# A change to a kernel

A Trainium2 kernel in raw Bass. Each change is traced through the code before it is run; then its result is given, and at the end why.

## The inputs

From the reference program:

~~~python
D_MODEL = 2048
BATCH = 1
SEQ = 256
DEPTH = 1
N_MIXERS = 4
N_META = 16
D_FF = 5632
DEEPNORM_ALPHA = (2 * DEPTH) ** 0.25
DEEPNORM_BETA = (8 * DEPTH) ** -0.25
LN_EPS = 1e-5
RWKV_HEAD_DIM = 64
RWKV_HEADS = D_MODEL // RWKV_HEAD_DIM
RWKV_DECAY_LORA = max(32, int(round(1.8 * D_MODEL ** 0.5 / 32)) * 32)
RWKV_AAA_LORA = max(32, int(round(1.8 * D_MODEL ** 0.5 / 32)) * 32)
RWKV_GATE_LORA = max(32, int(round(0.6 * D_MODEL ** 0.8 / 32)) * 32)
RWKV_GN_EPS = 64e-5
RG_BLOCKS = 16
D_RNN = ((4 * D_MODEL // 3) // (RG_BLOCKS * 8)) * RG_BLOCKS * 8
RG_BLOCK_DIM = D_RNN // RG_BLOCKS
RG_C = 8.0
CONV_W = 4
FOX_HEAD_DIM = 128
FOX_HEADS = D_MODEL // FOX_HEAD_DIM
FOX_BLOCK = 128
ML_HEADS = 8
ML_QK = D_MODEL // 2
ML_V = D_MODEL
ML_DQK = ML_QK // ML_HEADS
ML_DV = ML_V // ML_HEADS
ML_CHUNK = 64
ML_EPS = 1e-6
kernel_name = 'hybrid_interleaved_rwkv7_rglru_fox_mlstm'
~~~

The reference program's inputs, by name, type and shape:

~~~text
x: float32 [1, 256, 2048]
meta_tokens: float32 [16, 2048]
ln_g: float32 [1, 3, 2048]
ln_b: float32 [1, 3, 2048]
ffn_in: float32 [1, 2, 2048, 11264]
ffn_out: float32 [1, 2, 5632, 2048]
rwkv_mix: float32 [6, 2048]
rwkv_w_rkv: float32 [3, 2048, 2048]
rwkv_w0: float32 [2048]
rwkv_w1: float32 [2048, 96]
rwkv_w2: float32 [96, 2048]
rwkv_a0: float32 [2048]
rwkv_a1: float32 [2048, 96]
rwkv_a2: float32 [96, 2048]
rwkv_g1: float32 [2048, 256]
rwkv_g2: float32 [256, 2048]
rwkv_k_k: float32 [2048]
rwkv_k_a: float32 [2048]
rwkv_r_k: float32 [32, 64]
rwkv_gn_g: float32 [2048]
rwkv_gn_b: float32 [2048]
rwkv_w_o: float32 [2048, 2048]
rg_w_in: float32 [2048, 5376]
rg_conv_w: float32 [4, 2688]
rg_conv_b: float32 [2688]
rg_w_a: float32 [16, 168, 168]
rg_b_a: float32 [2688]
rg_w_x: float32 [16, 168, 168]
rg_b_x: float32 [2688]
rg_lambda: float32 [2688]
rg_w_o: float32 [2688, 2048]
fox_w_in: float32 [2048, 6160]
fox_b_f: float32 [16]
fox_w_o: float32 [2048, 2048]
ml_w_in: float32 [2048, 6160]
ml_b_if: float32 [2, 8]
ml_norm_g: float32 [2048]
ml_w_o: float32 [2048, 2048]
~~~

## The kernel

This version passes the check below. Parts that the changes do not touch are left out, as marked.

~~~python
from contextlib import ExitStack
from math import exp
import numpy as np
import concourse.bass as bass
from concourse import mybir
F32 = mybir.dt.float32
F32R = mybir.dt.float32r
ALU = mybir.AluOpType
ACT = mybir.ActivationFunctionType
P = 128
D = 2048
D_FF = 5632
SEQ = 256
N_META = 16
L = SEQ + N_META
KD = D // P
KF = D_FF // P
HEAD = 64
# ... lines 19 to 29 left out
KB = 4
# ... lines 31 to 35 left out
NVEC = 19
# ... lines 37 to 60 left out
    def __init__(self, weight, column, step, width=WIDE):
        self.weight, self.column, self.step, self.width = weight, column, step, width
# ... lines 63 to 70 left out
    count = {"staged": 0, "pairs": 0, "added": 0, "projected": 0}
    for ph in phases:
        ph.block0, ph.uses0 = block, list(uses)
        ph.staged0, ph.pairs0 = count["staged"], count["pairs"]
        ph.added0, ph.projected0 = count["added"], count["projected"]
        ph.blocks = ph.nb * len(ph.groups)
        ph.per_group = [len(range(s, ph.nb, RING)) for s in range(RING)]
# ... lines 78 to 84 left out
        elif ph.kind in ("out", "w_o"):
# ... lines 86 to 89 left out
        ph.end = block
def wait(eng, sem, value):
    if not isinstance(value, int) or value > 0:
        eng.wait_ge(sem, value)
def rwkv_layer(nc, x, meta, w, vec, const, out):
    with ExitStack() as ctx:
        def sem(name):
            return ctx.enter_context(nc.semaphore(name))
        XBYTES = KD * L * 4
# ... lines 99 to 101 left out
        def sb(name, shape, dt=F32):
            n = int(np.prod(shape[1:])) * 4
            t = nc.alloc_sbuf_tensor_at(name, shape, dt, offset=fixed[0])
            fixed[0] += (n + 31) // 32 * 32
            return t
        X = sb("X", [P, KD, L])
        rings0 = fixed[0]
        RAW = sb("RAW", [P, RING, KB, WIDE])
        WH = sb("WH", [P, RING, KB, WIDE], F32R)
        WL = sb("WL", [P, RING, KB, WIDE], F32R)
        C = {k: sb("c_" + k, [P, n]) for k, n in CONST_COLUMNS.items()}
        PAR = sb("PAR", [P, NVEC, KD])
        HALF = sb("HALF", [P, 2, KD])
# ... lines 115 to 120 stand in the diff
            n = int(np.prod(shape[1:])) * 4
            assert offset + n <= ARENA, (name, offset, n)
            return nc.alloc_sbuf_tensor_at(name, shape, dt, offset=at0 + offset)
        XA = at("XA", [P, 2, KD, L], 0, F32R)
        H = at("H", [P, 2, KF, L], 2 * XBYTES, F32R)
        TOKS = at("TOKS", [P, 3, D], 2 * XBYTES)
        VROWS = at("VROWS", [P, 3, P], 2 * XBYTES + 12 * D)
        SQ = at("SQ", [P, KD, L], 2 * XBYTES)
        OUT = at("OUT", [P, 2, D], 2 * XBYTES)
        XS = at("XS", [P, 2, 2, KD, L], 0, F32R)
        KVR = at("KVR", [P, 3, KD, L], 4 * XBYTES)
        XX = KVR[:, 2]
        LORA1 = at("LORA1", [P, KD, 2 * LORA + GATE], 0)
        MIXED = KVR
        LH = at("LH", [P, 4, L], 7 * XBYTES)
        XT = at("XT", [P, 2, L], 7 * XBYTES + 16 * L)
        YA = at("YA", [P, 2, KD, SEQ], 0, F32R)
        PS = ctx.enter_context(nc.psum_tensor("PS", [P, 8, 512], F32))
# ... lines 139 to 150 left out
        LANES = (0, 1)
# ... lines 152 to 165 left out
        TR = lanes(tmp2, "TR", 3 * NCH, 2, CHUNK)
        AR = both(tmp2, "AR", *BD)
        GAK, GR = lanes(tmp2, "GAK", *BD), lanes(tmp2, "GR", NCH, 3, CHUNK)
        LW = tmp2("LW", 4, 2 * P)
        RHS, UU = lanes(tmp2, "RHS", 2, CHUNK), lanes(tmp2, "UU", 2, CHUNK)
        odd_bonus, odd_gate = lanes(tmp2, "BNodd", SEQ), lanes(tmp2, "GGodd", SEQ)
        BN = [[STAGE[:, q, 0:SEQ] for q in LANES], [t[:] for t in odd_bonus]]
        GG = [[HV[:, q, 0:SEQ] for q in LANES], [t[:] for t in odd_gate]]
        RN = LWD
        RGB = at("RGB", [P, 2, SEQ], 7 * XBYTES + 24 * L)
# ... lines 176 to 182 stand in the diff
        hv_made, h_hi_made, h_lo_made = sem("hv_made"), sem("h_hi_made"), sem("h_lo_made")
        x_hi_made, x_lo_made = sem("x_hi_made"), sem("x_lo_made")
        turned, params_copied, params_halved = sem("turned"), sem("params_copied"), sem("params_halved")
        ln_mean, ln_centred, ln_squared, ln_var = sem("ln_mean"), sem("ln_centred"), sem("ln_squared"), sem("ln_var")
        ln_eps_added, ln_rooted, ln_inverted = sem("ln_eps_added"), sem("ln_rooted"), sem("ln_inverted")
        ln_scaled, ln_shifted = sem("ln_scaled"), sem("ln_shifted")
        lora1_landed, lora_mixed, lora_summed, lora_taken = (
            sem("lora1_landed"), sem("lora_mixed"), sem("lora_summed"), sem("lora_taken"))
        xx_made, mix_made, mix_hi_made, mix_lo_made = sem("xx_made"), sem("mix_made"), sem("mix_hi_made"), sem("mix_lo_made")
        y_hi_made, y_lo_made = sem("y_hi_made"), sem("y_lo_made")
        out_turned, out_stored = sem("out_turned"), sem("out_stored")
        out_copied_act, out_copied_dve = sem("out_copied_act"), sem("out_copied_dve")
        ident_landed, turned_copied = sem("ident_landed"), [sem("turned_even_copied"), sem("turned_odd_copied")]
        params_turned = sem("params_turned")
        ALL, REAL = slice(0, L), slice(N_META, L)
# ... lines 198 to 212 left out
        MIX_W, MIX_A, MIX_G = 3, 4, 5
        wkv = w["rwkv_w_rkv"]
        in0, out0 = ffn(0, ALL)
# ... lines 216 to 218 left out
        w_o = square("w_o", w["rwkv_w_o"], lambda h, k: YA[:, h, k, :], REAL, lambda j: (y_lo_made, KB * (j + 1)))
# ... lines 220 to 230 left out
        def load_blocks(sp, ph, between=None):
            def body(t, first):
                for g, grp in enumerate(ph.groups):
                    for j in range(ph.nb):
# ... lines 235 to 237 left out
                        wait(sp, lo_made, block_of(ph, t, g, j) - 2)
                        rows = grp.weight[j * KB * P:(j + 1) * KB * P, :].rearrange("(k p) n -> p k n", p=P)
# ... lines 240 to 243 left out
        def split_hi(act, ph, t, g, j):
            slot, width = j % RING, ph.groups[g].width
            use = ph.uses0[slot] + (t * len(ph.groups) + g) * ph.per_group[slot] + j // RING
            act.wait_ge(raw_landed[slot], 16 * use + 16)
            wait(act, blocks_multiplied, block_of(ph, t, g, j) - 2)
            nc.scalar.activation(WH[:, slot, :, 0:width], RAW[:, slot, :, 0:width], ACT.Copy).then_inc(hi_made, 1)
        def split_lo(dve, ph, t, g, j):
            slot, width = j % RING, ph.groups[g].width
            dve.wait_ge(hi_made, block_of(ph, t, g, j) + 1)
            wait(dve, blocks_multiplied, block_of(ph, t, g, j) - 2)
            nc.vector.tensor_tensor(WL[:, slot, :, 0:width], RAW[:, slot, :, 0:width],
                                    WH[:, slot, :, 0:width].bitcast(F32), ALU.subtract).then_inc(lo_made, 1)
        def wait_for_banks(pe, ph, t, g):
# ... lines 257 to 259 left out
            if ph.kind == "in":
                if g == 0:
                    wait(pe, stage_filled, ph.staged0 + t)
                else:
                    wait(pe, hv_made, ph.pairs0 + t)
            elif ph.kind in ("out", "w_o"):
# ... lines 266 to 277 stand in the diff
                        for m in range(0, grp.width, P):
                            mw = min(P, grp.width - m)
                            o = PS[0:mw, 2 * g + m // P, 0:ph.n]
                            for k in range(KB):
                                kk = j * KB + k
                                hi, lo = WH[:, slot, k, m:m + mw], WL[:, slot, k, m:m + mw]
                                nc.tensor.matmul(o, hi, ph.rhs(0, kk), start=(kk == 0), stop=False)
                                nc.tensor.matmul(o, hi, ph.rhs(1, kk), start=False, stop=False)
                                mm = nc.tensor.matmul(o, lo, ph.rhs(0, kk), start=False,
                                                      stop=(kk == ph.nb * KB - 1))
                        mm.then_inc(blocks_multiplied, 1)
                    if ph.kind in ("out", "w_o") and (g or not first):
                        sum_residual(pe, ph, t if g else t - 1, 1 - g, start=first)
            loop(pe, ph, body)
        def sum_residual(pe, ph, t, g, start=False, stop=False):
            pe.wait_ge(residual_added, ph.added0 + 2 * t + g + 1)
            for i in range(2):
                mm = nc.tensor.matmul(PS[:, 4, 0:ph.n], C["ones_mean"][:], X[:, tile_at(4 * t + 2 * g + i), ph.tok],
# ... lines 296 to 299 left out
        def epilogue_act(act, ph, t, g):
# ... lines 301 to 317 left out
        def epilogue_dve(dve, ph, t, g):
            if ph.kind == "in" and g == 1:
# ... lines 320 to 322 left out
                nc.vector.tensor_tensor(HV[:, :, 0:ph.n], STAGE[:, :, 0:ph.n],
                                        PS[:, 2:4, 0:ph.n], ALU.mult).then_inc(hv_made, 1)
            elif ph.kind in ("out", "w_o"):
                dve.wait_ge(stage_filled, ph.staged0 + 2 * t + g + 1)
                xt = X[:, bass.ds(4 * t + 2 * g, 2), ph.tok]
                nc.vector.scalar_tensor_tensor(out=xt, in0=xt, scalar=ALPHA, in1=STAGE[:, :, 0:ph.n],
                                               op0=ALU.mult, op1=ALU.add).then_inc(residual_added, 1)
        def split_hidden(dve, ph, t):
            dve.wait_ge(h_hi_made, ph.pairs0 + t + 1)
            to = bass.ds(2 * t, 2)
            nc.vector.tensor_tensor(H[:, 1, to, ph.tok], HV[:, :, 0:ph.n], H[:, 0, to, ph.tok].bitcast(F32),
                                    ALU.subtract).then_inc(h_lo_made, 1)
        AHEAD = 3
        def with_epilogues(eng, ph, split, epilogue, late=None, side=None, ahead=0, after=None, close=True):
            last = len(ph.groups) - 1
            def body(t, first):
                for g in range(last + 1):
                    for j in range(ph.nb):
                        k = 4 * t + 2 * g + j // 2
                        mixes = side and ph.side is not None and j % 2
                        if mixes and eng is nc.vector:
                            mix_dve(eng, ph.side, k, j // 2)
                        if not (first and g == 0 and j < ahead):
                            split(eng, ph, t, g, j)
                        before = not first or g > 0
                        if j == 1 and before:
                            epilogue(eng, ph, t if g else t - 1, g - 1 if g else last)
                        if j == 2 and before and late and g == 0:
                            late(eng, ph, t - 1)
                        if after and not before:
                            if j == 1:
                                epilogue(eng, after, after.steps - 1, len(after.groups) - 1)
                            if j == 2 and after.kind == "in" and eng is nc.vector:
                                split_hidden(eng, after, after.steps - 1)
                        if mixes:
                            side(eng, ph.side, k, j // 2)
            loop(eng, ph, body)
            if close:
                epilogue(eng, ph, ph.steps - 1, last)
        def mix_tile(dve, to, vector, k):
            return nc.vector.scalar_tensor_tensor(out=to, in0=XX[:, k, :], scalar=PAR[:, V_MIX + vector, bass.ds(k, 1)],
                                                  in1=X[:, k, :], op0=ALU.mult, op1=ALU.add)
        def mix_dve(dve, v, k, half):
# ... lines 366 to 370 left out
            mix_tile(dve, XT[:, half], MIXES[v], k).then_inc(mix_made, 1)
        def mix_lo_dve(dve, v, k, half):
            dve.wait_ge(mix_hi_made, KD * v + k + 1)
            buf = (v + 1) % 2
            nc.vector.tensor_tensor(XS[:, buf, 1, k, :], XT[:, half], XS[:, buf, 0, k, :].bitcast(F32),
                                    ALU.subtract).then_inc(mix_lo_made, 1)
        def mix_act(act, v, k, half):
            act.wait_ge(mix_made, KD * v + k + 1)
# ... lines 379 to 384 stand in the diff
                                 start=(k == 0), stop=(k == KD - 1))
                nc.tensor.matmul(PS[0:LORA, 7, 0:L], LORA1[:, k, LORA:2 * LORA], MIXED[:, 1, k],
                                 start=(k == 0), stop=(k == KD - 1)).then_inc(lora_summed, 1)
            for k in range(KD):
                pe.wait_ge(lora_mixed, 2 * KD + k + 1)
                for m in range(2):
                    at_ = 2 * LORA + P * m
# ... lines 392 to 412 stand in the diff
        def lora_act(act):
            act.wait_ge(lora_summed, KD)
            nc.scalar.activation(LH[0:LORA, 0, :], PS[0:LORA, 6, 0:L], ACT.Tanh).then_inc(lora_taken, 1)
            nc.scalar.activation(LH[0:LORA, 1, :], PS[0:LORA, 7, 0:L], ACT.Copy).then_inc(lora_taken, 1)
            act.wait_ge(lora_summed, KD + 1)
            nc.scalar.activation(LH[:, 2:4, :], PS[:, 4:6, 0:L], ACT.Sigmoid).then_inc(lora_taken, 1)
        PARTS = 8
        PK = KD // PARTS
        def ln_pe(pe, n, ph):
            N = ph.n
            sum_residual(pe, ph, ph.steps - 1, 1, stop=True).then_inc(ln_mean, 1)
            for q in range(PARTS):
                pe.wait_ge(ln_squared, PARTS * n + q + 1)
                for k in range(q * PK, (q + 1) * PK):
                    mm = nc.tensor.matmul(PS[:, 5, 0:N], C["ones_mean"][:], SQ[:, k, 0:N],
                                          start=(k == 0), stop=(k == KD - 1))
            mm.then_inc(ln_var, 1)
        def ln_act(act, n, tok, between=None):
            N = tok.stop - tok.start
            for q in range(PARTS):
                act.wait_ge(ln_centred, PARTS * n + q + 1)
                nc.scalar.activation(SQ[:, q * PK:(q + 1) * PK, 0:N], X[:, q * PK:(q + 1) * PK, tok], ACT.Square)\
# ... lines 435 to 440 stand in the diff
            act.wait_ge(ln_scaled, KD * n + k + 1)
            nc.scalar.activation(X[:, k, tok], X[:, k, tok], ACT.Identity, bias=PAR[:, V_LN_B + n, k:k + 1])\
              .then_inc(ln_shifted, 1)
        def ln_dve(dve, n, tok, between=None):
            N = tok.stop - tok.start
            dve.wait_ge(ln_mean, n + 1)
            for q in range(PARTS):
                xq = X[:, q * PK:(q + 1) * PK, tok]
                nc.vector.tensor_tensor(xq, xq, PS[:, 4:5, 0:N].to_broadcast((P, PK, N)), ALU.subtract)\
# ... lines 450 to 453 left out
            nc.vector.tensor_scalar(RS[:, 0:N], PS[:, 5, 0:N], LN_EPS, None, ALU.add).then_inc(ln_eps_added, 1)
# ... lines 455 to 461 left out
        def x_hi_act(act, f, k, tok):
            nc.scalar.activation(XA[:, 0, k, tok], X[:, k, tok], ACT.Copy).then_inc(x_hi_made, 1)
        def x_lo_dve(dve, f, k, tok):
            dve.wait_ge(x_hi_made, KD * f + k + 1)
            nc.vector.tensor_tensor(XA[:, 1, k, tok], X[:, k, tok], XA[:, 0, k, tok].bitcast(F32), ALU.subtract)\
              .then_inc(x_lo_made, 1)
        OUT_BY_DVE = 5
        def out_copied(i):
            return (out_copied_dve, i + 1) if i < OUT_BY_DVE else (out_copied_act, i + 1 - OUT_BY_DVE)
        def out_piece(i):
            return OUT[:, i % 2, 4 * P * (i // 2):4 * P * (i // 2 + 1)]
# ... lines 473 to 485 stand in the diff
            turned_ready turned_taken gram_ready lt_masked gak_masked grb_masked grk_masked gram_taken
            ti_off ti_first tt_off tt_first z_ready z_masked t_ready ti_added tt_added
            rhs_ready rhs_copied u_ready u_copied y_ready s_ready s_made s_decayed y_taken
            gn_mean gn_centred gn_squared gn_var gn_eps gn_rooted gn_inverted gn_scaled
            bonus_ready bonus_scaled bonus_added blocks_cleared pads_cleared ones_set""".split()
        S = {n: sem(n) for n in names}
        NI = KD // 2
# ... lines 493 to 495 left out
        FLAT = PS[:].rearrange("p b n -> p (b n)")
# ... lines 497 to 515 left out
        def each_chunk(q, n, lhs, rhs, c0=0):
            for c in range(c0, NCH):
                at_ = 2048 * q + 2 * LP * n + P * c
                mm = nc.tensor.matmul(FLAT[:, at_:at_ + P], lhs(c), rhs(c), start=True, stop=True)
# ... lines 520 to 525 left out
        def count(i, q, step=0, steps=1):
            return 2 * steps * i + 2 * step + q + 1
# ... lines 528 to 533 left out
        def scan_sp(sp):
            def second_lora(i):
                cols = bass.ds(2 * P * i, 2 * P)
                sp.dma_start(LW[0:LORA, 0, :], w["rwkv_w2"][:, cols]).then_inc(S["lora_landed"], 16)
                sp.dma_start(LW[0:LORA, 1, :], w["rwkv_a2"][:, cols]).then_inc(S["lora_landed"], 16)
                sp.dma_start(LW[:, 2:4, :], w["rwkv_g2"].rearrange("(k p) n -> p k n", p=P)[:, :, cols])\
                  .then_inc(S["lora_landed"], 16)
            sp.wait_ge(blocks_multiplied, proj_r.end)
            second_lora(0)
            with sp.Fori(1, NI) as i:
                sp.wait_ge(S["zg_made"], count(i - 1, 1))
                second_lora(i)
        def scan_act(act):
            A = nc.scalar.activation
            def w_tanh(f, q):
                act.wait_ge(S["vectors_picked"], count(f, q))
                act.wait_ge(S["zw_made"], count(f, q))
                A(real(LWD[q]), bank(q, 3, L), ACT.Tanh, bias=PP[q][:, W0:W0 + 1], scale=0.5).then_inc(S["w_tanh"], 1)
            def a_tanh(f, q):
                act.wait_ge(S["za_made"], count(f, q))
                A(real(AA[q]), bank(q, 3, L), ACT.Tanh, bias=PP[q][:, A0:A0 + 1], scale=0.5).then_inc(S["a_tanh"], 1)
# ... lines 555 to 568 left out
            def v_double(f, q):
                for h in range(2):
                    rows = slice(HEAD * h, HEAD * (h + 1))
                    A(VBD[q][rows, 0, h, PAD:CHUNK], KVR[rows, 1, 2 * f + q, 0:N_META], ACT.Copy)\
                        .then_inc(S["v_doubled"], 1)
                    A(VBD[q][rows, 1:NCH, h, :], KVR[rows, 1, 2 * f + q, REAL].rearrange("p (c t) -> p c t", c=NY),
                      ACT.Copy).then_inc(S["v_doubled"], 1)
            def take_gram(i, q):
                act.wait_ge(S["lt_masked"], count(i, q))
                act.wait_ge(S["ti_off"], count(i, q))
                A(RAW_RB[q], product(q, 1)[:, 1:NCH, 1], ACT.Copy).then_inc(S["gram_taken"], 1)
                A(RAW_K[q], product(q, 2), ACT.Copy).then_inc(S["gram_taken"], 1)
# ... lines 581 to 587 left out
            def gn_square(j, q):
                act.wait_ge(S["gn_centred"], count(j, q))
                A(YQ[q], YC[q], ACT.Square).then_inc(S["gn_squared"], 1)
            def gn_root(j, q):
                act.wait_ge(S["gn_eps"], count(j, q))
                A(RG[q], RG[q], ACT.Sqrt).then_inc(S["gn_rooted"], 1)
            def middle(i, parity, first, last):
                def every(step, *arguments):
                    for q in LANES:
                        step(arguments[0], q, *arguments[1:])
# ... lines 598 to 613 left out
                for c in range(NCH):
                    for q in LANES:
                        act.wait_ge(S["rhs_ready"], count(i, q, c, NCH))
                        A(square_of(RHS[q]), bank(q, 0, P), ACT.Copy).then_inc(S["rhs_copied"], 1)
                    for q in LANES:
                        act.wait_ge(S["u_ready"], count(i, q, c, NCH))
                        A(square_of(UU[q]), bank(q, 0, P), ACT.Copy).then_inc(S["u_copied"], 1)
                    if c == 0 and not last:
                        every(norm_root, i + 1)
                    if c == 1 and not last:
                        if not first:
                            act.wait_ge(S["pair_done"], count(i - 1, 1))
# ... lines 626 to 628 left out
                for q in LANES:
                    act.wait_ge(S["y_ready"], count(i, q, NY - 1, NY))
                    if not first:
                        act.wait_ge(S["pair_done"], count(i - 1, q))
# ... lines 633 to 638 left out
            for step in (k_squared, v_double, w_tanh, a_tanh):
                for q in LANES:
                    step(0, q)
            for q in LANES:
                exps(0, q, 0)
            for q in LANES:
                norm_root(0, q)
# ... lines 646 to 654 stand in the diff
        def scan_pool(pool):
            PT = nc.gpsimd.tensor_tensor
            def k_double(f, q):
                pool.wait_ge(S["k2_made"], count(f, q))
                pool.wait_ge(S["ei_made"], count(f, q))
                for h in range(2):
                    rows = slice(HEAD * h, HEAD * (h + 1))
                    PT(KBD[q][rows, :, h, :], K2[q][rows], EI[q][rows], ALU.mult).then_inc(S["k_doubled"], 1)
                pool.wait_ge(S["k_doubled"], 2 * count(f, q))
            def make_r(f, q, parity):
                PT(AR[parity][q][:, 1:NCH, 1, :], pair_chunks(2, 2 * f + q), E[parity][q][:, 1:NCH, 1:CHUNK + 1],
                   ALU.mult).then_inc(S["rc_made"], 1)
            def make_b(f, q):
                pool.wait_ge(S["kk_made"], count(f, q))
                PT(real(TH[q]), real(KK[q]), real(AA[q]), ALU.mult).then_inc(S["b_plain"], 1)
            def a_double(f, q, parity):
                pool.wait_ge(S["ac_made"], count(f, q))
                PT(ABD[q][:], spread(AR[parity][q][:, :, 0, :]), masked("bd"), ALU.mult).then_inc(S["a_doubled"], 1)
            def put_out(j, q, parity):
                pool.wait_ge(S["bonus_added"], count(j, q))
                pool.wait_ge(S["gate_copied"], count(j, q))
                PT(KVR[:, 2, 2 * j + q, REAL], YC[q], GG[parity][q], ALU.mult).then_inc(S["pair_done"], 1)
            def mask_gram(i):
# ... lines 678 to 680 left out
                for q in LANES:
                    pool.wait_ge(S["gram_taken"], 2 * count(i, q))
                    PT(GR[q][:, 1:NCH, 1], RAW_RB[q], incl(), ALU.mult).then_inc(S["grb_masked"], 1)
                for q in LANES:
                    PT(GAK[q][:], spread(RAW_K[q][:, :, 0]), masked("bd_strict"), ALU.mult)\
                        .then_inc(S["gak_masked"], 1)
                    PT(GR[q][:, 1:NCH, 2], RAW_K[q][:, 1:NCH, 1], incl(), ALU.mult).then_inc(S["grk_masked"], 1)
            def middle(i, parity, first, last):
# ... lines 689 to 692 left out
                for c in range(1, NY):
                    for q in LANES:
                        end = E[parity][q][:, c, CHUNK:CHUNK + 1].rearrange("p (o t) -> p o t", o=1)
                        pool.wait_ge(S["s_made"], count(i, q, c - 1, NY))
                        PT(SW[q][:], SS[q][:], end.to_broadcast((P, 2, CHUNK)), ALU.mult).then_inc(S["s_decayed"], 1)
# ... lines 698 to 710 left out
            pool.wait_ge(const_landed, 16 * (len(CONST_COLUMNS) - 1))
# ... lines 712 to 735 left out
        def scan_pe(pe):
            M = nc.tensor.matmul
# ... lines 738 to 748 left out
            def make_zg(f, q):
                pe.wait_ge(S["norm_eps"], count(f, q))
                for k in range(2):
                    mm = M(bank(q, 3, SEQ), LW[:, 2 + k, P * q:P * (q + 1)], LH[:, 2 + k, REAL],
# ... lines 753 to 765 left out
            def turn(i, q, r):
# ... lines 767 to 770 left out
                for j, n in enumerate(TURNS[r]):
                    mm = nc.tensor.transpose(bank(q, 3, 512)[:, P * j:P * (j + 1)],
# ... lines 773 to 840 left out
            def chunks(i, parity, last):
                V, B, K = 0, NCH, 2 * NCH
                for c in range(NCH):
                    y = [bank(q, 2, NY * P)[:, P * (c - 1):P * c] for q in LANES]
                    for q in LANES:
# ... lines 846 to 849 left out
                        mm = M(bank(q, 0, P), matrix(GAK[q], c), matrix(TR[q], V + c), start=True, stop=(c == 0))
                        if c == 0:
                            mm.then_inc(S["rhs_ready"], 1)
# ... lines 853 to 880 left out
            def middle(i, parity, first, last):
                for q in LANES:
                    gram(i, q, parity, first)
                levels(i, first, last)
                chunks(i, parity, last)
            pe.wait_ge(lora_taken, 3)
            pe.wait_ge(projected, proj_r.projected0 + KD // 2)
            pe.wait_ge(S["lora_landed"], 48)
            for step in (make_zw, make_za, sum_norm, make_zg, sum_bonus):
                for q in LANES:
                    step(0, q)
            iterations(pe, middle)
# ... lines 893 to 898 stand in the diff
                nc.vector.tensor_copy(PP[q][:, 0:NVEC], PAR[:, :, 2 * f + q])
                nc.vector.tensor_copy(PP[q][:, NVEC:NVEC + 2], HALF[:, :, 2 * f + q]).then_inc(S["vectors_picked"], 1)
            def decay(f, q):
                dve.wait_ge(S["w_tanh"], count(f, q))
                TS(real(LWD[q]), real(LWD[q]), -DECAY / 2, -DECAY / 2, ALU.mult, ALU.add).then_inc(S["decay_made"], 1)
            def cumulate(f, q):
                dve.wait_ge(S["decay_made"], count(f, q))
                nc.vector.tensor_tensor_scan(flat(CUM[q]), C["restart"][:], flat(LWD[q]), 0.0,
                                             ALU.mult, ALU.add).then_inc(S["cum_made"], 1)
            def halve_a(f, q):
                dve.wait_ge(S["a_tanh"], count(f, q))
                TS(real(AA[q]), real(AA[q]), 0.5, 0.5, ALU.mult, ALU.add).then_inc(S["a_made"], 1)
# ... lines 911 to 915 left out
            def make_k2(f, q):
                dve.wait_ge(S["ka_made"], count(f, q))
                STT(out=real(K2[q]), in0=real(TH[q]), scalar=1.0, in1=KVR[:, 0, 2 * f + q, :],
                    op0=ALU.add, op1=ALU.mult).then_inc(S["k2_made"], 1)
            def norm_eps(f, q):
                dve.wait_ge(S["norm_summed"], count(f, q))
                dve.wait_ge(S["cum_made"], count(f, q))
                TS(real(RN[q]), bank(q, 3, L), 1e-12, None, ALU.add).then_inc(S["norm_eps"], 1)
# ... lines 924 to 926 left out
            def make_kk(f, q):
                dve.wait_ge(S["norm_inverted"], count(f, q))
                STT(out=real(KK[q]), in0=KVR[:, 0, 2 * f + q, :], scalar=PP[q][:, V_KK:V_KK + 1],
                    in1=real(RN[q]), op0=ALU.mult, op1=ALU.mult).then_inc(S["kk_made"], 1)
            def bonus_rk(f, q):
                dve.wait_ge(S["norm_eps"], count(f, q))
                dve.wait_ge(S["k2_made"], count(f, q))
                STT(out=SQK[q][:, 1:NCH], in0=pair_chunks(2, 2 * f + q), scalar=PP[q][:, V_RK:V_RK + 1],
                    in1=K2[q][:, 1:NCH], op0=ALU.mult, op1=ALU.mult).then_inc(S["bonus_rk_made"], 1)
            def make_a(f, q, parity):
                dve.wait_ge(S["kk_made"], count(f, q))
                dve.wait_ge(S["e_made"], count(f, q))
                STT(out=AR[parity][q][:, :, 0, :], in0=KK[q][:], scalar=-1.0, in1=E[parity][q][:, :, 0:CHUNK],
                    op0=ALU.mult, op1=ALU.mult).then_inc(S["ac_made"], 1)
            def b_double(f, q):
                dve.wait_ge(S["ei_made"], count(f, q))
                dve.wait_ge(S["b_plain"], count(f, q))
                for h in range(2):
                    rows = slice(HEAD * h, HEAD * (h + 1))
                    TTEN(BBD[q][rows, :, h, :], TH[q][rows], EI[q][rows], ALU.mult).then_inc(S["b_doubled"], 1)
# ... lines 947 to 950 left out
            def gn_centre(j, q):
                dve.wait_ge(S["gn_mean"], count(j, q))
                TTEN(YC[q], YC[q], bank(q, 3, SEQ), ALU.subtract).then_inc(S["gn_centred"], 1)
            def gn_eps(j, q):
                dve.wait_ge(S["gn_var"], count(j, q))
                TS(RG[q], bank(q, 3, SEQ), GN_EPS, None, ALU.add).then_inc(S["gn_eps"], 1)
            def gn_invert(j, q):
                dve.wait_ge(S["gn_rooted"], count(j, q))
                nc.vector.reciprocal(RG[q], RG[q]).then_inc(S["gn_inverted"], 1)
            def gn_scale(j, q):
                dve.wait_ge(S["gn_inverted"], count(j, q))
                STT(out=YC[q], in0=YC[q], scalar=PAR[:, V_GN_G, bass.ds(2 * j + q, 1)], in1=RG[q],
                    op0=ALU.mult, op1=ALU.mult).then_inc(S["gn_scaled"], 1)
# ... lines 964 to 968 left out
            def mask_gram(i):
                for q in LANES:
# ... lines 971 to 973 left out
                    TTEN(TI[q][:], product(q, 0), masked("off1"), ALU.mult).then_inc(S["ti_off"], 1)
# ... lines 975 to 978 left out
            def every(step, *arguments):
                for q in LANES:
                    step(arguments[0], q, *arguments[1:])
# ... lines 982 to 1024 left out
            def chunks(i, parity, last):
# ... lines 1026 to 1029 left out
                for c in range(NY):
                    for q in LANES:
# ... lines 1032 to 1034 left out
                        if c == 0:
                            TS(SS[q][:], s, end, None, ALU.mult).then_inc(S["s_made"], 1)
# ... lines 1037 to 1053 left out
            def middle(i, parity, first, last):
                mask_gram(i)
                levels(i, parity, first, last)
# ... lines 1057 to 1059 left out
            dve.wait_ge(S["ones_set"], 4)
            every(pick, 0)
            for step in (decay, cumulate, halve_a, scale_ka, norm_eps, make_k2, bonus_rk, norm_invert, make_kk):
                every(step, 0)
            dve.wait_ge(S["blocks_cleared"], BLOCKS + 6)
            every(make_a, 0, 0)
# ... lines 1066 to 1083 stand in the diff
                        for n in range(v.shape[0]):
                            r = row + n
                            sp.dma_start(VROWS[KD * (r % 8):KD * (r % 8) + KD, r // 8, :],
                                         v[n].rearrange("(k p) -> k p", p=P)).then_inc(vectors_landed, 16)
                        row += v.shape[0]
                    for name in const:
                        if name != "ident":
                            sp.dma_start(C[name][:], const[name]).then_inc(const_landed, 16)
                load_blocks(sp, in0, vectors_and_constants)
                load_blocks(sp, out0)
# ... lines 1094 to 1098 left out
                for ph in (proj_k, proj_v, proj_r):
                    load_blocks(sp, ph)
                scan_sp(sp)
                sp.wait_ge(S["y_taken"], KD)
                for ph in phases[-3:]:
                    load_blocks(sp, ph)
                for i in range(8):
                    kg, tt = i // 2, i % 2
                    sp.wait_ge(*out_copied(i))
                    cols = slice(4 * P * kg, 4 * P * (kg + 1))
                    sp.dma_start(out[P * tt:P * (tt + 1), cols], OUT[:, tt, cols]).then_inc(out_stored, 16)
# ... lines 1110 to 1115 stand in the diff
                for kg in range(4):
                    for i in range(3 * kg, 3 * kg + 3):
                        if i % 2 == 0:
                            act.wait_ge(turned, i + 1)
                            nc.scalar.activation(turned_target(i), turned_source(i), ACT.Copy)\
                              .then_inc(turned_copied[0], 1)
                    wait_for_x(act, kg)
                    for k in range(4 * kg, 4 * kg + 4):
                        x_hi_act(act, 0, k, ALL)
                    if kg < AHEAD:
# ... lines 1126 to 1131 left out
                for k in range(KD):
                    mix_act(act, 0, k, k % 2)
                for j in range(AHEAD):
                    split_hi(act, proj_k, 0, 0, j)
                lora_act(act)
                with_epilogues(act, proj_k, split_hi, epilogue_act, side=mix_act, ahead=AHEAD, close=False)
# ... lines 1138 to 1147 stand in the diff
                ln_act(act, 1, REAL, lambda: split_hi(act, in1, 0, 0, 2))
                for k in range(KD + 1):
                    if k < KD:
                        shift_act(act, 1, k, REAL)
                    if k > 0:
                        act.wait_ge(ln_shifted, KD + k)
                        x_hi_act(act, 1, k - 1, REAL)
                with_epilogues(act, in1, split_hi, epilogue_act, ahead=AHEAD, close=False)
                with_epilogues(act, out1, split_hi, epilogue_act, after=in1)
# ... lines 1157 to 1159 left out
                for i in range(OUT_BY_DVE, 8):
                    act.wait_ge(out_turned, i + 1)
                    nc.scalar.activation(out_piece(i), PS[:, i], ACT.Copy).then_inc(out_copied_act, 1)
            @block.vector
            def _(dve):
                for kg in range(4):
                    for i in range(3 * kg, 3 * kg + 3):
                        if i % 2:
                            dve.wait_ge(turned, i + 1)
                            nc.vector.tensor_copy(turned_target(i), turned_source(i)).then_inc(turned_copied[1], 1)
                    for k in range(4 * kg, 4 * kg + 4):
# ... lines 1171 to 1183 stand in the diff
                    if k < KD:
                        mix_dve(dve, 0, k, k % 2)
                    if k > 0:
                        mix_lo_dve(dve, 0, k - 1, (k - 1) % 2)
                for j in range(AHEAD):
                    split_lo(dve, proj_k, 0, 0, j)
                with_epilogues(dve, proj_k, split_lo, epilogue_dve, side=mix_lo_dve, ahead=AHEAD)
# ... lines 1191 to 1201 stand in the diff
                ln_dve(dve, 1, REAL, lambda: split_lo(dve, in1, 0, 0, 2))
                for k in range(KD + 2):
                    if k < KD:
                        scale_dve(dve, 1, k, REAL)
                    if k > 1:
                        x_lo_dve(dve, 1, k - 2, REAL)
                with_epilogues(dve, in1, split_lo, epilogue_dve, late=split_hidden, ahead=AHEAD, close=False)
                with_epilogues(dve, out1, split_lo, epilogue_dve, after=in1)
                ln_dve(dve, 2, REAL)
                for k in range(KD):
                    scale_dve(dve, 2, k, REAL)
                for i in range(OUT_BY_DVE):
                    dve.wait_ge(out_turned, i + 1)
                    nc.vector.tensor_copy(out_piece(i), PS[:, i]).then_inc(out_copied_dve, 1)
# ... lines 1216 to 1244 stand in the diff
                    multiply(pe, ph)
                scan_pe(pe)
                multiply(pe, w_o)
                ln_pe(pe, 1, w_o)
                for ph in (in1, out1):
                    multiply(pe, ph)
                ln_pe(pe, 2, out1)
                for i in range(8):
                    kg, tt = i // 2, i % 2
                    pe.wait_ge(ln_shifted, 2 * KD + 4 * kg + 4)
                    at_ = N_META + P * tt
                    for k in range(4):
                        mm = nc.tensor.transpose(PS[:, i, P * k:P * (k + 1)], X[:, 4 * kg + k, at_:at_ + P],
                                                 C["ident"][:])
                    mm.then_inc(out_turned, 1)
CONST_COLUMNS = {k: a.shape[1] for k, a in constants().items()}
# ... lines 1261 to 1278 left out
~~~

## The check

Each version is built for the chip and then run in the instruction-level simulator with its race detector on. The run must end, and the outputs must be finite and agree with the reference within bounds. A version can fail by a data race, a semaphore race, a deadlock, NaN or inf, wrong values, a read of memory that it has not written, or a refusal by the build. The simulator fills memory that was never written with NaN and refuses most reads of bytes that still belong to an earlier tile. The race detector takes semaphore waits and drains, with what follows from them, as order. Queue order serves between TensorE's matmuls and transposes, except in the row-tile case below; on another engine it does not order a compute instruction's write after an earlier compute instruction's read, whatever the distance. It also counts as data races, when nothing orders them, two engines on one PSUM bank and 32-partition quadrant, reads included; two matmuls from different row tiles of one tiling mode into one bank and quadrant; and two Pool instructions in which different Q7 cores both read or both write the same 16 partitions, the cores being counted from each operand's start partition. A wait on an engine's compute instruction covers its earlier compute instructions. Most reads of SBUF or PSUM bytes last written under another tensor's name are refused, padding included.

## Change 1, to the kernel above

~~~diff
--- before.py
+++ after.py
@@ -115,6 +115,7 @@
         STAGE = sb("STAGE", [P, 2, L])
         HV = sb("HV", [P, 2, L])
         RS = sb("RS", [P, L])
+        ZERO, ROOT = sb("ZERO", [P, 1]), sb("ROOT", [P, 1])
         at0 = fixed[0]
         assert at0 + ARENA <= nc.sbuf_usable_end, (at0 + ARENA, nc.sbuf_usable_end)
         def at(name, shape, offset, dt=F32):
@@ -176,7 +177,9 @@
         RG = [RGB[:, q] for q in LANES]
         YC = [XT[:, q, 0:SEQ] for q in LANES]
         YQ = [SQK[q][:].rearrange("p c t -> p (c t)")[:, CHUNK:] for q in LANES]
-        const_landed, tokens_landed, vectors_landed = sem("const_landed"), sem("tokens_landed"), sem("vectors_landed")
+        const_landed, vectors_landed = sem("const_landed"), sem("vectors_landed")
+        tokens_landed = [sem("tokens_landed_half0"), sem("tokens_landed_half1")]
+        zero_set, root_loaded = sem("zero_set"), sem("root_loaded")
         raw_landed = [sem(f"raw_landed{s}") for s in range(RING)]
         hi_made, lo_made, blocks_multiplied = sem("hi_made"), sem("lo_made"), sem("blocks_multiplied")
         stage_filled, residual_added, projected = sem("stage_filled"), sem("residual_added"), sem("projected")
@@ -266,12 +269,14 @@
                 wait(pe, stage_filled, ph.staged0 + turn)
             else:
                 wait(pe, projected, ph.projected0 + turn)
-        def multiply(pe, ph):
+        def multiply(pe, ph, before_block=None):
             def body(t, first):
                 for g, grp in enumerate(ph.groups):
                     wait_for_banks(pe, ph, t, g)
                     for j in range(ph.nb):
                         slot = j % RING
+                        if first and before_block:
+                            before_block(g, j)
                         if first and g == 0:
                             pe.wait_ge(*ph.ready(j))
                         pe.wait_ge(lo_made, block_of(ph, t, g, j) + 1)
@@ -379,6 +384,7 @@
             nc.scalar.activation(XS[:, (v + 1) % 2, 0, k, :], XT[:, half], ACT.Copy).then_inc(mix_hi_made, 1)
         def lora_pe(pe):
             pe.wait_ge(lora1_landed, 48)
+            pe.wait_ge(params_copied, 1)
             for k in range(KD):
                 pe.wait_ge(lora_mixed, 2 * k + 2)
                 nc.tensor.matmul(PS[0:LORA, 6, 0:L], LORA1[:, k, 0:LORA], MIXED[:, 0, k],
@@ -392,21 +398,21 @@
                     mm = nc.tensor.matmul(PS[:, 4 + m, 0:L], LORA1[:, k, at_:at_ + P], MIXED[:, 0, k],
                                           start=(k == 0), stop=(k == KD - 1))
             mm.then_inc(lora_summed, 1)
+        def shift_pool(pool):
+            for k in range(KD):
+                pool.wait_ge(ln_shifted, k + 1)
+                nc.gpsimd.tensor_tensor(XX[:, k, 1:L], X[:, k, 0:L - 1], X[:, k, 1:L], ALU.subtract)\
+                  .then_inc(xx_made, 1)
+                nc.gpsimd.tensor_tensor(XX[:, k, 0:1], ZERO[:], X[:, k, 0:1], ALU.subtract).then_inc(xx_made, 1)
         def lora_dve(dve):
             for k in range(3):
                 scale_dve(dve, 0, k, ALL)
-            for k in range(KD + 1):
+            for k in range(KD):
                 if k + 3 < KD:
                     scale_dve(dve, 0, k + 3, ALL)
-                if k < KD:
-                    dve.wait_ge(ln_shifted, k + 1)
-                    nc.vector.tensor_tensor(XX[:, k, 1:L], X[:, k, 0:L - 1], X[:, k, 1:L], ALU.subtract)\
-                      .then_inc(xx_made, 1)
-                    nc.vector.tensor_scalar(XX[:, k, 0:1], X[:, k, 0:1], -1.0, None, ALU.mult).then_inc(xx_made, 1)
-                if k > 0:
-                    dve.wait_ge(xx_made, 2 * k)
-                    mix_tile(dve, MIXED[:, 0, k - 1], MIX_W, k - 1).then_inc(lora_mixed, 1)
-                    mix_tile(dve, MIXED[:, 1, k - 1], MIX_A, k - 1).then_inc(lora_mixed, 1)
+                dve.wait_ge(xx_made, 2 * k + 2)
+                mix_tile(dve, MIXED[:, 0, k], MIX_W, k).then_inc(lora_mixed, 1)
+                mix_tile(dve, MIXED[:, 1, k], MIX_A, k).then_inc(lora_mixed, 1)
             for k in range(KD):
                 dve.wait_ge(lora_summed, k + 1)
                 mix_tile(dve, MIXED[:, 0, k], MIX_G, k).then_inc(lora_mixed, 1)
@@ -435,6 +441,8 @@
                   .then_inc(ln_squared, 1)
             if between:
                 between()
+            act.wait_ge(zero_set, 1)
+            nc.scalar.activation(ROOT[:], ZERO[:], ACT.Sqrt).then_inc(root_loaded, 1)
             act.wait_ge(ln_eps_added, n + 1)
             nc.scalar.activation(RS[:, 0:N], RS[:, 0:N], ACT.Sqrt).then_inc(ln_rooted, 1)
         def shift_act(act, n, k, tok):
@@ -473,13 +481,19 @@
         TOK_ROWS = [P, P, L - 2 * P]
         def turned_source(i):
             kg, tt = i // 3, i % 3
-            return PS[:, i % 4].rearrange("p (k t) -> p k t", k=4)[:, :, 0:TOK_ROWS[tt]]
+            return PS[:, 4 + i % 4].rearrange("p (k t) -> p k t", k=4)[:, :, 0:TOK_ROWS[tt]]
         def turned_target(i):
             kg, tt = i // 3, i % 3
             return X[:, 4 * kg:4 * kg + 4, P * tt:P * tt + TOK_ROWS[tt]]
         def wait_for_x(eng, kg):
             eng.wait_ge(turned_copied[0], (3 * kg + 4) // 2)
             eng.wait_ge(turned_copied[1], (3 * kg + 3) // 2)
+        def y_hi_act(act, k):
+            nc.scalar.activation(YA[:, 0, k], KVR[:, 2, k, REAL], ACT.Copy).then_inc(y_hi_made, 1)
+        def y_lo_dve(dve, k):
+            dve.wait_ge(y_hi_made, k + 1)
+            nc.vector.tensor_tensor(YA[:, 1, k], KVR[:, 2, k, REAL], YA[:, 0, k].bitcast(F32), ALU.subtract)\
+              .then_inc(y_lo_made, 1)
         names = """pair_done lora_landed vectors_picked zw_made za_made zg_made gate_copied w_tanh a_tanh
             decay_made a_made k_squared norm_summed norm_eps norm_rooted norm_inverted kk_made cum_made e_made
             ei_made ac_made rc_made b_plain ka_made k2_made b_doubled a_doubled k_doubled v_doubled bonus_rk_made
@@ -646,9 +660,19 @@
             for q in LANES:
                 gate(0, q, 0)
             iterations(act, middle)
-            for step in (gn_square, gn_root):
-                for q in LANES:
-                    step(NI - 1, q)
+            for q in LANES:
+                gn_square(NI - 1, q)
+            split_hi(act, w_o, 0, 0, 0)
+            for k in range(KB):
+                y_hi_act(act, k)
+            for q in LANES:
+                gn_root(NI - 1, q)
+            split_hi(act, w_o, 0, 0, 1)
+            for k in range(KB, KD - 2):
+                y_hi_act(act, k)
+            act.wait_ge(S["pair_done"], KD)
+            for k in range(KD - 2, KD):
+                y_hi_act(act, k)
         PADS, BLOCKS = 8, 6
         RAW_RB = [TR[q][:, NCH:NCH + 2].rearrange("p a h t -> p (a h) t") for q in LANES]
         RAW_K = [TR[q][:, 2 * NCH:3 * NCH] for q in LANES]
@@ -893,6 +917,8 @@
             for step in (gn_mean, gn_var):
                 for q in LANES:
                     step(NI - 1, q)
+            for q in LANES:
+                pe.wait_ge(S["gn_eps"], count(NI - 1, q))
         def scan_dve(dve):
             TTEN, TS, STT = nc.vector.tensor_tensor, nc.vector.tensor_scalar, nc.vector.scalar_tensor_tensor
             def pick(f, q):
@@ -1066,18 +1092,29 @@
             every(b_double, 0)
             every(bonus, 0, 0)
             iterations(dve, middle)
-            for step in (gn_centre, gn_eps, gn_invert, gn_scale):
+            for step in (gn_centre, gn_eps):
+                every(step, NI - 1)
+            split_lo(dve, w_o, 0, 0, 0)
+            for k in range(KB):
+                y_lo_dve(dve, k)
+            for step in (gn_invert, gn_scale):
                 every(step, NI - 1)
             every(add_bonus, NI - 1, 1)
+            split_lo(dve, w_o, 0, 0, 1)
+            for k in range(KB, KD):
+                y_lo_dve(dve, k)
         with nc.Block() as block:
             @block.sync
             def _(sp):
-                tokens = [(TOKS[0:N_META, 0], meta), (TOKS[N_META:P, 0], x[0:P - N_META]),
-                          (TOKS[:, 1], x[P - N_META:2 * P - N_META]),
-                          (TOKS[0:L - 2 * P, 2], x[2 * P - N_META:SEQ])]
+                tokens = []
+                for half in range(2):
+                    f = slice(D // 2 * half, D // 2 * (half + 1))
+                    tokens += [(TOKS[0:N_META, 0, f], meta[:, f]), (TOKS[N_META:P, 0, f], x[0:P - N_META, f]),
+                               (TOKS[:, 1, f], x[P - N_META:2 * P - N_META, f]),
+                               (TOKS[0:L - 2 * P, 2, f], x[2 * P - N_META:SEQ, f])]
                 sp.dma_start(C["ident"][:], const["ident"]).then_inc(ident_landed, 16)
-                for dst, src in tokens:
-                    sp.dma_start(dst, src).then_inc(tokens_landed, 16)
+                for n, (dst, src) in enumerate(tokens):
+                    sp.dma_start(dst, src).then_inc(tokens_landed[n // 4], 16)
                 def vectors_and_constants():
                     row = 0
                     for v in vec:
@@ -1110,6 +1147,9 @@
                 sp.wait_ge(out_stored, 8 * 16)
             @block.gpsimd
             def _(pool):
+                nc.gpsimd.memset(ZERO[:], 0.0).then_inc(zero_set, 1)
+                pool.wait_ge(zero_set, 1)
+                shift_pool(pool)
                 scan_pool(pool)
             @block.scalar
             def _(act):
@@ -1138,10 +1178,7 @@
                 with_epilogues(act, proj_v, split_hi, epilogue_act, side=mix_act, after=proj_k, close=False)
                 with_epilogues(act, proj_r, split_hi, epilogue_act, after=proj_v)
                 scan_act(act)
-                act.wait_ge(S["pair_done"], KD)
-                for k in range(KD):
-                    nc.scalar.activation(YA[:, 0, k], KVR[:, 2, k, REAL], ACT.Copy).then_inc(y_hi_made, 1)
-                with_epilogues(act, w_o, split_hi, epilogue_act, close=False)
+                with_epilogues(act, w_o, split_hi, epilogue_act, ahead=2, close=False)
                 split_hi(act, in1, 0, 0, 0)
                 split_hi(act, in1, 0, 0, 1)
                 epilogue_act(act, w_o, w_o.steps - 1, 1)
@@ -1171,13 +1208,13 @@
                         x_lo_dve(dve, 0, k, ALL)
                     if kg < AHEAD:
                         split_lo(dve, in0, 0, 0, kg)
+                with_epilogues(dve, in0, split_lo, epilogue_dve, late=split_hidden, ahead=AHEAD, close=False)
+                with_epilogues(dve, out0, split_lo, epilogue_dve, after=in0)
                 dve.wait_ge(params_turned, 1)
-                nc.vector.tensor_copy(PAR[:].rearrange("p v k -> p (v k)"), PS[:, 4, 0:NVEC * KD])\
+                nc.vector.tensor_copy(PAR[:].rearrange("p v k -> p (v k)"), PS[:, 7, 0:NVEC * KD])\
                   .then_inc(params_copied, 1)
                 dve.wait_ge(params_copied, 1)
                 nc.vector.tensor_scalar(HALF[:], PAR[:, V_W0:V_W0 + 2], 0.5, None, ALU.mult).then_inc(params_halved, 1)
-                with_epilogues(dve, in0, split_lo, epilogue_dve, late=split_hidden, ahead=AHEAD, close=False)
-                with_epilogues(dve, out0, split_lo, epilogue_dve, after=in0)
                 ln_dve(dve, 0, ALL)
                 lora_dve(dve)
                 for k in range(KD + 1):
@@ -1191,11 +1228,7 @@
                 with_epilogues(dve, proj_v, split_lo, epilogue_dve, side=mix_lo_dve)
                 with_epilogues(dve, proj_r, split_lo, epilogue_dve)
                 scan_dve(dve)
-                for k in range(KD):
-                    dve.wait_ge(y_hi_made, k + 1)
-                    nc.vector.tensor_tensor(YA[:, 1, k], KVR[:, 2, k, REAL], YA[:, 0, k].bitcast(F32), ALU.subtract)\
-                      .then_inc(y_lo_made, 1)
-                with_epilogues(dve, w_o, split_lo, epilogue_dve, close=False)
+                with_epilogues(dve, w_o, split_lo, epilogue_dve, ahead=2, close=False)
                 split_lo(dve, in1, 0, 0, 0)
                 split_lo(dve, in1, 0, 0, 1)
                 epilogue_dve(dve, w_o, w_o.steps - 1, 1)
@@ -1216,29 +1249,31 @@
             @block.tensor
             def _(pe):
                 pe.wait_ge(ident_landed, 16)
-                pe.wait_ge(tokens_landed, 64)
-                for i in range(12):
-                    kg, tt = i // 3, i % 3
-                    rows = TOK_ROWS[tt]
-                    if i >= 4:
-                        pe.wait_ge(turned_copied[i % 2], i // 2 - 1)
-                    for k in range(4):
-                        mm = nc.tensor.transpose(PS[:, i % 4, P * k:P * k + rows],
-                                                 TOKS[0:rows, tt, P * (4 * kg + k):P * (4 * kg + k + 1)],
-                                                 C["ident"][0:rows, 0:rows])
-                    mm.then_inc(turned, 1)
-                pe.wait_ge(vectors_landed, 16 * NVEC)
-                for r in range(3):
-                    rows = min(P, KD * NVEC - P * r)
-                    mm = nc.tensor.transpose(PS[:, 4, P * r:P * r + rows], VROWS[0:rows, r, :],
-                                             C["ident"][0:rows, 0:rows])
-                mm.then_inc(params_turned, 1)
-                wait_for_x(pe, 3)
-                for ph in (in0, out0):
-                    multiply(pe, ph)
-                    if ph is in0:
-                        pe.wait_ge(const_landed, 16 * (len(const) - 1))
-                        pe.wait_ge(params_copied, 1)
+                def turn_tokens(g, j):
+                    if g == 0:
+                        if j % 2 == 0:
+                            pe.wait_ge(tokens_landed[j // 2], 64)
+                        for i in range(3 * j, 3 * j + 3):
+                            tt = i % 3
+                            rows = TOK_ROWS[tt]
+                            if i >= 4:
+                                pe.wait_ge(turned_copied[i % 2], i // 2 - 1)
+                            for k in range(4):
+                                mm = nc.tensor.transpose(PS[:, 4 + i % 4, P * k:P * k + rows],
+                                                         TOKS[0:rows, tt, P * (4 * j + k):P * (4 * j + k + 1)],
+                                                         C["ident"][0:rows, 0:rows])
+                            mm.then_inc(turned, 1)
+                    elif j == 3:
+                        wait_for_x(pe, 3)
+                        pe.wait_ge(vectors_landed, 16 * NVEC)
+                        for r in range(3):
+                            rows = min(P, KD * NVEC - P * r)
+                            mm = nc.tensor.transpose(PS[:, 7, P * r:P * r + rows], VROWS[0:rows, r, :],
+                                                     C["ident"][0:rows, 0:rows])
+                        mm.then_inc(params_turned, 1)
+                multiply(pe, in0, turn_tokens)
+                pe.wait_ge(const_landed, 16 * (len(const) - 1))
+                multiply(pe, out0)
                 ln_pe(pe, 0, out0)
                 lora_pe(pe)
                 for ph in (proj_k, proj_v, proj_r):
~~~

### Trace

1. Hunks in order.
 - `ZERO`, `ROOT`: two [P,1] fixed tiles, 64 bytes padded.
 - Semaphores: `tokens_landed` becomes two; `zero_set` and `root_loaded` are new.
 - `multiply`: a `before_block` hook on the first trip.
 - `lora_pe`: waits `params_copied`.
 - `shift_pool`: XX is made on Pool instead of DVE; `lora_dve` loses its lag of one.
 - `ln_act`: an extra Sqrt of ZERO into ROOT.
 - `turned_source`: banks 4 to 7 instead of 0 to 3.
 - `y_hi_act`, `y_lo_dve`: the YA splits become helpers.
 - `scan_act`, `scan_pe`, `scan_dve`: tails interleave w_o's splits 0 and 1 and YA; PE gains waits on `gn_eps`.
 - Sync: eight token DMAs. Pool: memset and `shift_pool`. ACT and DVE: w_o with `ahead=2`, params copy moved after out0 and to bank 7.
 - PE: token turns run inside in0.

2. Token halves. DMAs n=0..3 increment `tokens_landed[0]`, n=4..7 `[1]`, each reaching 64. Turn j reads columns 512j to 512j+511. j=0,1 lie in columns 0..1023, j=2,3 in 1024..2047. The waits at j=0 and j=2 ask for the full 64, so every byte is landed.

3. Turn banks. i uses bank 4+i%4. i=4 waits `turned_copied[0]>=1` (copy of i=0); i=5 waits `[1]>=1` (i=1); i=6 waits `[0]>=2` (i=2); i=11 waits `[1]>=4` (i=7, the fourth odd). All correct. in0's matmuls write `2 * g + m // P`, banks 0..3, so copies from banks 4..7 do not meet them.

4. Does interleaving deadlock? PE turns i=0,1,2, then needs `ready(0)` and `lo_made>=1`. ACT at kg=0 copies i=0,2, waits `turned_copied` 2 and 1, makes x_hi 0..3, then splits block 0; DVE copies i=1 and follows. PE multiplies block 0, then turns 3,4,5. For j=3 the turns come before the `lo_made>=4` wait, and ACT and DVE reach block 3's split after kg=3, asking only `blocks_multiplied>=1`. No cycle, provided in0's left-out `ready(j)` counts per block, as w_o's printed one does.

5. Params. At g=1, j=3, `wait_for_x(pe, 3)` asks 6 and 6, all twelve copies, before bank 7 is rewritten. `vectors_landed` cannot hang: it was formerly met before any multiplication at all. DVE reads bank 7 after out0. PE in out0 writes banks 0..3 and 4, LN uses 4 and 5; the next writer of bank 7 is `lora_pe`, which waits `params_copied`. DVE copies before `ln_dve`, so there is no cycle.

6. Is PAR read too soon? LN's scale follows on DVE after `dve.wait_ge(params_copied, 1)`, and ACT's bias follows `ln_scaled`. in0 and out0's printed epilogue lines read no PAR.

7. Do H writes strike TOKS or VROWS? They span 24576+1536=26112 bytes at `2 * XBYTES`, under H. The first H write follows `hv_made`, which depends on g=1's last block. That matmul comes after the params transposes on PE, and a wait on it covers them. Closed.

8. ZERO: written once by the Pool memset; Pool waits `zero_set` itself and ACT waits it too. ROOT's three writes are separated by LN chains through DVE's waits on `ln_rooted`. The 64 bytes of growth are not summed here. Sqrt of zero is finite.

9. Pool shift. Operands are SBUF fp32, all starting at partition 0, so each core stays on its own 16 partitions. Pool waits `ln_shifted>=k+1`; X[k] is final. Each k gives two increments; DVE waits 2 at k=0, 18 at k=8, 32 at k=15. DVE's look-ahead scale writes X[k+3], other bytes.
 XX lies at 6 to 7 XBYTES, under H's tail (95744 bytes is 5.5 XBYTES from 2). out0's reads of H end before `ln_mean`, which precedes `ln_scaled` and `ln_shifted`. Ordered. The first column is 0 - X, equal to the former -1 * X.

10. Pool then enters `scan_pool` later than before. Shift waits only on ACT and DVE work preceding the projections. The printed consumers of Pool's early scan work, such as `ones_set` and `blocks_cleared`, lie inside the scan. No cycle shows.

11. Scan tail, values. ACT makes y_hi for k=0..3 and 4..13 before `pair_done` 16. ACT's last middle waits `pair_done` up to count(6,1)=14, so columns 0..13 of KVR[:,2] are finished. 14 and 15 follow the wait for 16. DVE's y_lo waits `y_hi_made>=k+1`.

12. Scan tail, cycles. ACT: gn_square, split 0 (raw data need `y_taken`=16; ACT's middle has taken the y sums by then), y_hi 0..3, gn_root. DVE: gn_eps, split_lo 0, y_lo 0..3, gn_invert, gn_scale, add_bonus, split_lo 1. gn_root needs gn_eps, which precedes all of DVE's waits on ACT here. The final `pair_done` needs add_bonus, placed before split_lo 1. It runs through. `ahead=2` skips exactly j=0,1, so no split is doubled.

13. PSUM for w_o. Its matmuls can now start before the last pair ends. `bank(q, 3)` is bank 3 or 7, and the last reader is gn_eps. PE waits both `gn_eps` counts, and these follow gn_centre and the y copies from bank 2. gn_root onward and `put_out` stay in SBUF. No bank conflict.

14. Overlays. Which live scan buffers lie under YA, WH and WL? In the tail the live ones are YC and RG (beyond 7 XBYTES), YQ (in SQK) until gn_var, and BN[1] and GG[1]. The allocators are left out.
 YA hi for k=0..3 touches arena bytes 0..4095 before gn_var is known done. The rest of YA hi and WH slot 1 come after gn_root, hence after gn_var. YA lo and WL come after gn_eps.
 `odd_bonus` and `odd_gate` are the last of the listed `tmp2` tiles. TR 15360, AR 10240, GAK 5120, GR 7680, LW 4096 and RHS with UU 2048 come to 44544 bytes before them. That exceeds the 36864 bytes of rings, so one contiguous allocation cannot sit wholly in the rings. From arena byte 0 or later, the odd tiles would start past YA's 32768. SQK's place stays unseen; a clash would need it in WH slot 0 or YA's first 4 KiB.

15. Other readers of those bytes: PE's scan matmuls precede gn_mean, which gn_centred and so gn_square follow. Pool's s_decayed steps are consumed by DVE earlier. Of Pool's work only `put_out` of the last pair stays open, reading YC and GG[1].

16. Weighing: no printed line yields a failure. The riskiest access is the early write of YA and WH slot 0 over scan buffers, closed for all but YQ and the odd tiles by gn_square's wait on `gn_centred`. The next is w_o's early PSUM use, closed by `pe.wait_ge(S["gn_eps"], count(NI - 1, q))`. The forecast is a pass; a race through an unseen overlay is the remaining doubt.

Verdict before the run: it passes the check (chance of passing: 77 in 100).

### Result

The version passed the check.

## Why change 1 passed

A near version failed with a data race:

~~~text
RaceCondition: Single-core race (core 0)
READ(ZERO_74) without proper synchronization with prior op WRITE(ZERO_74) which is Pool instruction #5, but this READ is only synchronized with Pool instructions through #4.
Prior Instruction I-1239 :  PL Memset out=[dt.float32@ZERO_74_set:[[1, 128], [1, 1]]] mode=Const constant=0  update:S[zero_set]++1
Current Instruction I-2127 : ACT Activation out=[dt.float32@ROOT_75_set:[[1, 128], [1, 1]]] in=[dt.float32@ZERO_74_set:[[1, 128], [1, 1]], 0, 1, 0] func=ActivationFunctionType.Sqrt  update:S[root_loaded]++1
~~~

From that version to this one:

~~~diff
--- before.py
+++ after.py
@@ -442,4 +442,5 @@
             if between:
                 between()
+            act.wait_ge(zero_set, 1)
             nc.scalar.activation(ROOT[:], ZERO[:], ACT.Sqrt).then_inc(root_loaded, 1)
             act.wait_ge(ln_eps_added, n + 1)
~~~

The place most easily broken is the new dummy square root in `ln_act`: ACT reads `ZERO`, which Pool writes with `nc.gpsimd.memset(ZERO[:], 0.0).then_inc(zero_set, 1)`. The deciding rule is the check's: semaphore waits, with what follows from them, order two engines. The Trainium skill agrees that engines run in parallel and synchronise only through semaphores. Elapsed time orders nothing.

Here `act.wait_ge(zero_set, 1)` stands directly before the Sqrt. The near version lacks only that line. Its message names the pair: the Memset I-1239, Pool instruction #5, and the ACT Activation I-2127 reading `ZERO`, synchronised only through Pool #4.

No other printed wait supplies the order in the first LN. Pool's own `pool.wait_ge(zero_set, 1)` protects only Pool. Pool's next signals come from `shift_pool`, which itself waits `ln_shifted`, and `shift_act` increments that only after the Sqrt of `ln_act`. `ln_centred` comes from DVE after `ln_mean`, and neither depends on Pool in the printed lines.

`ROOT` has no printed reader, so a bad value there would likely not reach the output.

On a chip. No chip run of this version is shown, and a pass in the simulator leaves that open.

The trace in hindsight. The forecast was right. Step 8 decides it: "Pool waits `zero_set` itself and ACT waits it too" is exactly the line the near version lacks, though step 16 ranks other accesses as riskier.

One step does not hold: step 14's 36864 ring bytes. With `KB` of 4 and groups 256 columns wide they mean a `RING` of 3. The four-block phases would then put block 3 and block 4 in the same slot, and `split_hi` waits only for `blocks_multiplied` of `block_of(ph, t, g, j) - 2`, so block 4 could overwrite `WH` while block 3 is still being multiplied. A `RING` of 4 fits the printed waits and gives 49152 bytes, which 44544 does not exceed. The step's conclusion that one contiguous allocation cannot sit wholly in the rings therefore falls, and the odd tiles may lie there. 

Step 14 rests on left-out lines: `RING`, `WIDE`, `BD` and the `tmp2` allocator, so the place of the odd tiles stays unseen; its sum 44544 recounts correctly. Step 8's first and third writes of `ROOT`, step 7's H write and step 4's in0 `ready(j)` also lean on unprinted lines. The pass settles, for this checker, the doubts over YQ, the odd tiles and w_o's early PSUM use.

To carry over. When a change adds a small constant tile filled by one engine and read by others, check that each reading engine has its own wait, direct or following from another, on the fill before its first read; the writer's own wait and a long time gap do not serve.
